# A change to a kernel

A Trainium2 kernel in Tile for eight cores. Each change is traced through the code before it is run; then its result is given, and at the end why.

## The inputs

From the reference program:

~~~python
D_MODEL = 1024
BATCH = 1
SEQ = 2048
DEPTH = 1
D_MIX = D_MODEL
HEAD_DIM = 64
W_A = D_MIX // 4
W_B = D_MIX // 4
W_C = D_MIX - W_A - W_B
N_HEADS_A = W_A // HEAD_DIM
N_Q_HEADS = W_C // HEAD_DIM
GQA_GROUP = 4
N_KV_HEADS = N_Q_HEADS // GQA_GROUP
KV_W = N_KV_HEADS * HEAD_DIM
CHUNK = 128
CONV_WIDTH = 31
CONV_PAD = CONV_WIDTH // 2
WINDOW = 128
BLOCK = 128
N_BUCKETS = 32
MAX_DISTANCE = 128
LN_EPS = 1e-5
NEG_INF = -1e30
DEEPNORM_ALPHA = (2 * DEPTH) ** 0.25
DEEPNORM_BETA = (8 * DEPTH) ** -0.25
SPLITS = (W_A, W_A, W_A,
          W_B, W_B, W_B,
          W_C, KV_W, KV_W, W_C)
D_IN = 3 * W_A + 3 * W_B + 2 * W_C + 2 * KV_W
kernel_name = 'hybrid_gmlp_conformer_swa_deepnorm'
_drawn_inputs = setup_float32
def setup_float32(seed: int = 0) -> dict:
    key = jax.random.key(0)
    ks = jax.random.split(key, 20)
    f32 = jnp.float32
    nrm = lambda k, shape: jax.random.normal(k, shape, f32)
    return {
        'x': nrm(ks[0], (BATCH, SEQ, D_MODEL)),
        'ln_in_g': 1.0 + 0.05 * nrm(ks[1], (D_MODEL,)),
        'ln_in_b': 0.02 * nrm(ks[2], (D_MODEL,)),
        'w_in': nrm(ks[3], (DEPTH, D_MODEL, D_IN)) * D_MODEL ** -0.5,
        'gmlp_ln_g': 1.0 + 0.05 * nrm(ks[4], (DEPTH, W_A)),
        'gmlp_ln_b': 0.02 * nrm(ks[5], (DEPTH, W_A)),
        'w_spatial': nrm(ks[6], (DEPTH, N_HEADS_A, CHUNK, CHUNK)) * CHUNK ** -0.5,
        'b_spatial': 1.0 + 0.1 * nrm(ks[7], (DEPTH, N_HEADS_A, CHUNK)),
        'conv_w': nrm(ks[8], (DEPTH, CONV_WIDTH, W_B)) * CONV_WIDTH ** -0.5,
        'conv_b': 0.02 * nrm(ks[9], (DEPTH, W_B)),
        'conv_ln_g': 1.0 + 0.05 * nrm(ks[10], (DEPTH, W_B)),
        'conv_ln_b': 0.02 * nrm(ks[11], (DEPTH, W_B)),
        'attn_sink': 0.5 * nrm(ks[12], (DEPTH, N_Q_HEADS)),
        'rel_bias': 0.5 * nrm(ks[13], (N_BUCKETS, N_Q_HEADS)),
        'w_out': nrm(ks[14], (DEPTH, D_MIX, D_MODEL)) * (D_MIX ** -0.5) * DEEPNORM_BETA,
        'post_ln_g': 1.0 + 0.05 * nrm(ks[15], (DEPTH, D_MODEL)),
        'post_ln_b': 0.02 * nrm(ks[16], (DEPTH, D_MODEL)),
    }
def setup_float32(seed=0):
    import zlib
    import numpy as np
    out = dict(_drawn_inputs(seed))
    spreads = {}
    factors = {'gmlp_ln_g': 8.0,
     'gmlp_ln_b': 45.328,
     'b_spatial': 5.95,
     'conv_b': 8.0,
     'conv_ln_g': 8.0,
     'conv_ln_b': 43.067,
     'attn_sink': 64.0,
     'rel_bias': 5.396,
     'post_ln_b': 2.861}
    for name, (base, spread) in spreads.items():
        noise = np.random.default_rng([zlib.crc32(name.encode()), seed]).standard_normal(out[name].shape)
        drawn = base * np.exp(spread * noise) if base else spread * noise
        out[name] = __import__('jax').numpy.asarray(drawn.astype(out[name].dtype))
    for name, factor in factors.items():
        out[name] = (out[name] * factor).astype(out[name].dtype)
    return out
def setup_inputs():
    return {k: jnp.asarray(v).astype(jnp.bfloat16) for k, v in setup_float32(0).items()}
~~~

## The kernel

This version passes the check below.

~~~python
import contextlib
import math
import ml_dtypes
import numpy as np
import concourse.bass as bass
from concourse import mybir
from concourse.libnrt import PhysicalAddress, get_dma_mask_from_physical, logical_to_physical_core_id
F32 = mybir.dt.float32
BF = mybir.dt.bfloat16
ACT = mybir.ActivationFunctionType
OP = mybir.AluOpType
NEG = -1e30
EPS = 1e-5
ALPHA = 2.0 ** 0.25
POOL = mybir.EngineType.Pool
SP = mybir.EngineType.SP
PE_ = mybir.EngineType.PE
def input_shard_spec():
    return {"x": (None, ("core_a", "core_b", "hbm"), None)}
def _bucket(rel):
    n = abs(rel)
    if n < 8:
        b = n
    else:
        v = np.float32(np.log(np.float32(n) / np.float32(8.0))) / np.float32(math.log(128 / 8)) * np.float32(8)
        b = min(8 + int(v), 15)
    return b + (16 if rel > 0 else 0)
def kernel(tc, ins, outs):
    nc = tc.nc
    out = outs[0]
    x = ins["x"][0]
    w_in = ins["w_in"][0]
    w_out = ins["w_out"][0]
    bf = ml_dtypes.bfloat16
    ident_np = np.eye(128, dtype=np.float32)
    c_np = np.zeros((128, 672), np.float32)
    c_np[:, 288:416] = ident_np - 1.0 / 256.0
    c_np[:, 416:544] = -1.0 / 256.0
    c_np[:, 0:128] = ident_np
    c_np[:, 128:256] = ident_np[:, ::-1]
    c_np[0:64, 544:608] = ident_np[0:64, 0:64][:, ::-1]
    c_np[64:128, 608:672] = ident_np[0:64, 0:64][:, ::-1]
    c_np[:, 256:288] = np.tile(np.eye(32, dtype=np.float32), (4, 1))
    pair = np.tile(np.eye(64, dtype=np.float32) * 0.5, (2, 2))
    c32_np = np.concatenate([pair, pair * np.where(np.arange(128) < 64, 1.0, -1.0)[:, None]], axis=1).astype(np.float32)
    c32_d = nc.inline_tensor(c32_np, name="pairmat")
    c_bf = nc.inline_tensor(c_np.astype(bf), name="cmat")
    oh = np.zeros((33, 512), np.float32)
    for j in range(511):
        rel = j - 255
        if abs(rel) <= 128:
            oh[_bucket(rel), j] = 1.0
        else:
            oh[32, j] = NEG
    oh[32, 511] = NEG
    oh_d = nc.inline_tensor(oh.astype(bf), name="onehot")
    with (
        tc.sbuf_pool(name="sb", bufs=1) as sb,
        tc.sbuf_pool(name="wk", bufs=2) as wk,
        tc.psum_pool(name="ps", bufs=1) as ps,
        tc.tile_pool(name="dr", bufs=1, space=bass.MemoryType.DRAM) as dr,
    ):
        def ptile(tag, bufs, shape, dt=F32):
            return ps.tile(shape, dt, name=tag, tag=tag, bufs=bufs)
        def pA(shape, dt=F32):
            return ptile("pA", 3, shape, dt)
        mm = nc.tensor.matmul
        order = contextlib.ExitStack()
        order.enter_context(tc.manual_schedule())
        xs = sb.tile([128, 2, 1024], BF, name="xs")
        cm = sb.tile([128, 672], BF, name="cm")
        c32 = sb.tile([128, 256], F32, name="c32")
        ident = cm[:, 0:128]
        jrev = cm[:, 128:256]
        eye32 = cm[:, 256:288]
        jrev2 = cm[:, 544:672]
        oht = sb.tile([33, 512], BF, name="oht")
        rb = sb.tile([33, 8], BF, name="rb")
        sink = sb.tile([128, 8], BF, name="sink")
        vrow = sb.tile([16, 128], BF, name="vrow")
        vrow2 = sb.tile([6, 128], BF, name="vrow2")
        wl = sb.tile([8, 8, 4, 32], BF, name="wl")
        wt = sb.tile([128, 8, 2816], BF, name="wt")
        wv = w_in.rearrange("(k p) n -> p k n", p=128)
        bsr = sb.tile([128, 4, 128], BF, name="bsr")
        o128 = sb.tile([128, 64], BF, name="o128")
        nc.vector.memset(o128[:], 1.0 / 128.0)
        wsr = sb.tile([128, 4, 128], BF, name="wsr")
        gAb = sb.tile([128, 2, 256], BF, name="gAb")
        cw = ins["conv_w"][0]
        one1 = sb.tile([128, 128], BF, name="one1")
        nc.gpsimd.memset(one1[:], 1.0)
        nc.gpsimd.memset(wl[:].rearrange("u g s c -> u (g s c)").bitcast(F32), 0.0)
        nc.vector.memset(rb[32:33, :], 1.0)
        def wload(a, b):
            nc.sync.dma_start(out=wt[:, :, a:b], in_=wv[:, :, a:b])
        def frow(q, r0, nm, vr=vrow):
            a = ins[nm]
            a = a if len(a.shape) == 1 else a[0]
            n = a.shape[0] // 128
            q.dma_start(out=vr[r0:r0 + n, :], in_=a.rearrange("(k p) -> k p", p=128))
        for h in range(2):
            nc.sync.dma_start(out=xs[:, 0, h * 512:(h + 1) * 512], in_=x[0:128, h * 512:(h + 1) * 512])
        nc.sync.dma_start(out=xs[:, 1, :], in_=x[128:256, :])
        frow(nc.scalar, 0, "ln_in_g")
        frow(nc.scalar, 8, "ln_in_b")
        nc.scalar.dma_start(out=cm[:], in_=c_bf[:, :])
        nc.scalar.dma_start(out=rb[0:32, :], in_=ins["rel_bias"][:, :])
        nc.scalar.dma_start(out=oht[:], in_=oh_d[:, :])
        wload(2048, 2304)
        wload(768, 1280)
        nc.sync.dma_start(out=sink[:], in_=ins["attn_sink"][0].partition_broadcast(128))
        for s in range(4):
            nu = 8 if s < 3 else 7
            nc.sync.dma_start(out=wl[0:nu, :, s, :], in_=cw[s::4].rearrange("u (g c) -> u g c", c=32))
        zt0 = sb.tile([128, 1], F32, name="zt0")
        nc.vector.memset(zt0[:], 0.0)
        gl0 = sb.tile([128, 1], BF, name="gl0")
        nc.scalar.activation(gl0[:], zt0[:], ACT.Gelu_apprx_tanh)
        mhalf = sb.tile([128, 2], F32, name="mhalf")
        nc.gpsimd.memset(mhalf[:], -0.5)
        ones = sb.tile([128, 8], BF, name="ones")
        nc.gpsimd.memset(ones[:], 1.0 / 256.0)
        kvy = sb.tile([128, 4, 290], BF, name="kvy")
        for b in (0, 3):
            nc.gpsimd.memset(kvy[:, b, :], 0.0)
            nc.gpsimd.memset(kvy[:, b, 288:290], NEG)
        nc.gpsimd.memset(kvy[:, 1:3, 288:290], 0.0)
        halo = [kvy[:, 0, :], kvy[:, 3, :]]
        ots = [sb.tile([128, 8, 1024], BF, name="ot0")] + [sb.tile([128, 8, 512], BF, name=f"ot{c}") for c in (1, 2)]
        def rstd_of(var_ap, n, tag, eps=EPS):
            v = wk.tile([128, n], F32, name=tag + "v")
            nc.vector.tensor_scalar(v[:], var_ap, eps, None, op0=OP.add)
            r = wk.tile([128, n], F32, name=tag + "r")
            nc.gpsimd.tensor_tensor(r[:], v[:], mhalf[:, 0:n], op=OP.pow)
            return r
        def phys(arm):
            rk = arm.logical % 8
            base = arm.logical - rk
            return rk, [logical_to_physical_core_id(base + q, arm.node_id_4, trn_type="TRN2") for q in range(8)]
        def width(a, b):
            return bin(get_dma_mask_from_physical(a, b)).count("1")
        yT = sb.tile([128, 8, 256], BF, name="yT")
        with tc.collective(replica_groups=[list(range(8))], shared_outs=halo, sems=1, alternate_barrier_sems=True) as cc:
            pwu = ptile("pO", 1, [128, 128])
            def warm(n):
                for q in range(n):
                    mm(pwu[:], lhsT=one1[:], rhs=one1[:], start=True, stop=True)
            warm(40)
            warm(14)
            wload(0, 512)
            frow(nc.sync, 0, "conv_b", vrow2)
            frow(nc.sync, 2, "conv_ln_g", vrow2)
            frow(nc.sync, 4, "conv_ln_b", vrow2)
            wload(1536, 2048)
            nc.sync.dma_start(out=wsr[:], in_=ins["w_spatial"][0].rearrange("h i j -> i h j"))
            bt = sb.tile([128, 8, 512], BF, name="bt")
            bt2 = sb.tile([128, 2, 2, 448], BF, name="bt2")
            xh = sb.tile([128, 2, 1024], BF, name="xh")
            xT = sb.tile([128, 8, 256], BF, name="xT")
            mvs = []
            rs_ = []
            for i in range(2):
                st = wk.tile([128, 2, 6], F32, name="st")
                for h in range(2):
                    nc.vector.bn_stats(st[:, h, :], xs[:, i, h * 512:(h + 1) * 512])
                mv = wk.tile([128, 2], F32, name="mv")
                nc.vector.bn_aggr(mv[:], st[:])
                rs_.append(rstd_of(mv[:, 1:2], 1, "ln"))
                mvs.append(mv)
            fv = sb.tile([128, 32], F32, name="fv")
            nc.vector.tensor_scalar(xh[:, 0, :], xs[:, 0, :], mvs[0][:, 0:1], rs_[0][:, 0:1], op0=OP.subtract, op1=OP.mult)
            pv = pA([128, 16], BF)
            nc.tensor.transpose(pv[:], vrow[:], ident[0:16, 0:16])
            nc.vector.tensor_scalar(xh[:, 1, :], xs[:, 1, :], mvs[1][:, 0:1], rs_[1][:, 0:1], op0=OP.subtract, op1=OP.mult)
            nc.vector.tensor_copy(fv[:, 0:16], pv[:])
            ptd = pA([128, 4, 2, 128], BF)
            pte = pA([128, 2, 128], BF)
            pta = ptile("pS", 2, [128, 3, 2, 128], BF)
            src = [ptd[:, k] for k in range(4)] + [pte[:]] + [pta[:, k] for k in range(3)]
            for i in range(2):
                for k in (0, 5, 1, 6, 2, 7, 3, 4):
                    nc.tensor.transpose(src[k][:, i, :], xh[:, i, k * 128:(k + 1) * 128], ident)
            for k in (5, 6, 7, 0, 1, 2, 3, 4):
                o = xT[:, k, :].rearrange("p (a b) -> p a b", a=2)
                if k > 4:
                    nc.scalar.activation(o, src[k], ACT.Identity, bias=fv[:, 8 + k:9 + k], scale=fv[:, k:k + 1])
                else:
                    nc.vector.tensor_scalar(o, src[k], fv[:, k:k + 1], fv[:, 8 + k:9 + k], op0=OP.mult, op1=OP.add)
            warm(5)
            pk = pA([128, 2, 128])
            for n, k in enumerate((0, 5, 1, 2, 6, 3, 7, 4)):
                mm(pk[:].rearrange("p a b -> p (a b)"), lhsT=wt[:, k, 2048:2176], rhs=xT[:, k, :], start=(n == 0), stop=(n == 7))
            nc.scalar.copy(kvy[:, 1:3, 0:128], pk[:])
            pvv = pA([128, 2, 128])
            for i in range(2):
                for k in range(8):
                    mm(pvv[:, i, :], lhsT=xT[:, k, i * 128:(i + 1) * 128], rhs=wt[:, k, 2176:2304], start=(k == 0), stop=(k == 7))
            nc.vector.tensor_copy(kvy[:, 1:3, 128:256], pvv[:])
            def fproj(w0):
                p = pA([128, 2, 256])
                for ct in range(2):
                    for k in range(8):
                        mm(p[:, ct, :], lhsT=wt[:, k, w0 + ct * 128:w0 + ct * 128 + 128], rhs=xT[:, k, :], start=(k == 0), stop=(k == 7))
                return p
            lin = sb.tile([8, 512], BF, name="lin")
            pl = ptile("pT", 2, [8, 512])
            mm(pl[:], lhsT=rb[:], rhs=oht[:], start=True, stop=True)
            nc.scalar.copy(lin[:], pl[:])
            lind = dr.tile([8, 512], BF, name="lind")
            nc.sync.dma_start(out=lind[:], in_=lin[:])
            la = lind[:]
            y = sb.tile([128, 2, 256], BF, name="y")
            pb = fproj(1024)
            pa = fproj(768)
            nsink = sb.tile([128, 8], F32, name="nsink")
            nc.vector.tensor_scalar(nsink[:], sink[:], -1.0, None, op0=OP.mult)
            pv2 = pA([128, 6], BF)
            nc.tensor.transpose(pv2[:], vrow2[:], ident[0:6, 0:6])
            nc.vector.tensor_copy(fv[:, 16:22], pv2[:])
            gbB = sb.tile([128, 4], F32, name="gbB")
            nc.vector.tensor_scalar(gbB[:], fv[:, 18:22], 0.25 / ALPHA, None, op0=OP.mult)
            gbT = sb.tile([128, 4], F32, name="gbT")
            nc.vector.tensor_scalar(gbT[:], fv[:, 18:22], 0.5, None, op0=OP.mult)
            nsk2 = sb.tile([128, 2, 2], F32, name="nsk2")
            nsv = nsink[:].rearrange("p (g a b) -> p b a g", g=2, b=2)
            for b in range(2):
                nc.vector.tensor_copy(nsk2[64 * b:64 * b + 64], nsv[64 * b:64 * b + 64, b])
            sh2 = {}
            for a in range(2):
                for g in range(2):
                    t = sb.tile([128, 321], F32, name=f"sp{a}{g}")
                    nc.gpsimd.tensor_copy(t[:, 320:321], nsk2[:, a, g:g + 1])
                    sh2[a, g] = t
            sh = []
            for h in range(8):
                t = sb.tile([128, 385], F32, name=f"sh{h}")
                nc.gpsimd.tensor_copy(t[:, 384:385], nsink[:, h:h + 1])
                sh.append(t)
            pw = pA([128, 8, 8], BF)
            for g in range(8):
                nc.tensor.transpose(pw[:, g, :], wl[:, g].rearrange("u s c -> u (s c)"), ident[0:8, 0:8])
            wcol = sb.tile([128, 64], BF, name="wcol")
            nc.vector.tensor_scalar(wcol[:], pw[:].rearrange("p g u -> p (g u)"), 0.5, None, op0=OP.mult)
            w4 = sb.tile([128, 64, 32], BF, name="w4")
            for q in range(4):
                qs = slice(q * 16, q * 16 + 16)
                nc.gpsimd.tensor_tensor(w4[:, qs, :], wcol[:, qs].unsqueeze(2).to_broadcast([128, 16, 32]), eye32.unsqueeze(1).to_broadcast([128, 16, 32]), op=OP.mult)
            thb = wk.tile([128, 2, 256], BF, name="tha")
            nc.scalar.activation(thb[:], pb[:], ACT.Tanh, scale=0.5)
            for b, a0 in ((1, 0), (2, 240)):
                nc.vector.scalar_tensor_tensor(kvy[:, b, 256:288].rearrange("p (a b) -> p a b", a=2), thb[:, :, a0:a0 + 16], 1.0, pa[:, :, a0:a0 + 16], op0=OP.add, op1=OP.mult)
            nc.vector.scalar_tensor_tensor(y[:], thb[:], 1.0, pa[:], op0=OP.add, op1=OP.mult)
            for arm in tc.SwitchCoreId([POOL]):
                rk, ph = phys(arm)
                inc = 0
                for nb, dst, src in ((rk - 1, 0, 1), (rk + 1, 3, 2)):
                    if 0 <= nb < 8:
                        pa_ = PhysicalAddress.from_phys(ph[nb], node_id=arm.node_id_4)
                        cc.remote_dma(kvy[:, dst, :], kvy[:, src, :], remote_sem=cc.sems[0], pid=pa_.pnc, routing_id=pa_.rid,
                                      dma_engine_mask=get_dma_mask_from_physical(arm.pa.phys, ph[nb]))
                        inc += width(ph[nb], ph[rk])
                cc.wait_inc(cc.sems[0], inc, acquire=halo)
        yd = dr.tile([256, 288], BF, name="yd")
        ydv = yd[:].rearrange("(t p) n -> p t n", p=128)
        nc.sync.dma_start(out=ydv[:, :, 15:271], in_=y[:])
        nc.sync.dma_start(out=bt[:, :, 0:384], in_=bass.AP(la.tensor, la.offset, [[1, 128], [512, 8], [1, 384]]))
        nc.sync.dma_start(out=ydv[:, :, 0:15], in_=kvy[:, 3, 256:288].rearrange("p (a b) -> p a b", a=2)[:, :, 1:16])
        nc.sync.dma_start(out=ydv[:, :, 271:287], in_=kvy[:, 0, 256:288].rearrange("p (a b) -> p a b", a=2))
        for b in range(2):
            for a in range(2):
                nc.sync.dma_start(out=bt2[64 * b:64 * b + 64, a, :, 128:448], in_=bass.AP(la.tensor, la.offset + (2 * a + b) * 512 + 64, [[1, 64], [2048, 2], [1, 320]]))
        nc.sync.dma_start(out=bsr[:], in_=ins["b_spatial"][0].partition_broadcast(128))
        nc.sync.dma_start(out=gAb[:, 0, :], in_=ins["gmlp_ln_g"][0].partition_broadcast(128))
        nc.sync.dma_start(out=gAb[:, 1, :], in_=ins["gmlp_ln_b"][0].partition_broadcast(128))
        wload(512, 768)
        y4 = sb.tile([128, 8, 284], BF, name="y4")
        ya_ = yd[:]
        for s in range(4):
            nc.sync.dma_start(out=y4[32 * s:32 * s + 32], in_=bass.AP(ya_.tensor, ya_.offset + s, [[288, 32], [288 * 32, 8], [1, 284]]))
        wload(1280, 1536)
        wload(2304, 2816)
        wo = sb.tile([128, 8, 1024], BF, name="wo")
        nc.sync.dma_start(out=wo[:, 0:4, :], in_=w_out[0:512].rearrange("(k p) n -> p k n", p=128))
        nc.sync.dma_start(out=wo[0:64, 4:8, :], in_=w_out[512:768].rearrange("(k p) n -> p k n", p=64))
        nc.sync.dma_start(out=wo[64:128, 4:8, :], in_=w_out[768:1024].rearrange("(k p) n -> p k n", p=64))
        gpb = sb.tile([128, 2, 1024], BF, name="gpb")
        nc.sync.dma_start(out=gpb[:, 0, :], in_=ins["post_ln_g"][0].partition_broadcast(128))
        nc.sync.dma_start(out=gpb[:, 1, :], in_=ins["post_ln_b"][0].partition_broadcast(128))
        gp2 = sb.tile([128, 2, 512], BF, name="gp2")
        for i, nm_ in enumerate(("post_ln_g", "post_ln_b")):
            for n in range(2):
                nc.sync.dma_start(out=gp2[64 * n:64 * n + 64, i, :], in_=ins[nm_][0, n * 512:(n + 1) * 512].partition_broadcast(64))
        nc.sync.dma_start(out=c32[:], in_=c32_d[:, :])
        flg = sb.tile([128, 2], F32, name="flg")
        nc.gpsimd.tensor_copy(flg[:, 0:1], kvy[:, 0, 288:289])
        nc.gpsimd.tensor_copy(flg[:, 1:2], kvy[:, 3, 288:289])
        pu = fproj(0)
        ug = sb.tile([128, 2, 256], BF, name="ug")
        nc.scalar.activation(ug[:], pu[:], ACT.Gelu_apprx_tanh)
        pav = pA([128, 2, 256])
        av = sb.tile([128, 2, 256], BF, name="av")
        for c in range(2):
            for k in range(8):
                mm(pav[:, c, :], lhsT=xT[:, k, c * 128:(c + 1) * 128], rhs=wt[:, k, 256:512], start=(k == 0), stop=(k == 7))
        nc.scalar.activation(av[:], pav[:], ACT.Gelu_apprx_tanh)
        nc.scalar.activation(gl0[:], zt0[:], ACT.Exp)
        pws = pA([128, 4, 128], BF)
        for h in range(4):
            nc.tensor.transpose(pws[:, h, :], wsr[:, h, :], ident)
        wsT = sb.tile([128, 4, 128], BF, name="wsT")
        nc.scalar.copy(wsT[:], pws[:])
        mvA = sb.tile([128, 2, 2], F32, name="mvA")
        for c in range(2):
            st = wk.tile([128, 6], F32, name="stv")
            nc.vector.bn_stats(st[:], av[:, c, :])
            nc.vector.bn_aggr(mvA[:, c, :], st[:])
        rA = rstd_of(mvA[:, :, 1], 2, "lv")
        qT = sb.tile([128, 4, 2, 128], BF, name="qT")
        def qproj(t):
            pq = pA([128, 2, 128])
            for k in range(8):
                for g in range(2):
                    w0 = 1536 + 256 * g + 64 * t
                    mm(pq[64 * g:64 * g + 64].rearrange("p a b -> p (a b)"), lhsT=wt[:, k, w0:w0 + 64], rhs=xT[:, k, :],
                       start=(k == 0), stop=(k == 7), tile_position=(0, 64 * g), skip_group_check=True)
            nc.scalar.activation(qT[:, t, :, ::-1], pq[:], ACT.Copy, scale=0.125)
        vg = sb.tile([128, 2, 256], BF, name="vg")
        cgs = sb.tile([128, 4, 256], BF, name="cgs")
        jobs = [(0, t) for t in range(4)] + [(1, (hh, a)) for hh in range(2) for a in range(2)]
        stt = {}
        def S(j):
            c, t = jobs[j]
            W = 384 if c == 0 else 320
            nm = wk.tile([128, 2], F32, name="nm", bufs=3)
            rs = wk.tile([128, 2], F32, name="rs", bufs=3)
            p_sb = wk.tile([128, 2, 385], BF, name="p_sb", bufs=3)
            pss = []
            if c == 0:
                for g in range(2):
                    p = ptile("pS", 2, [128, 384])
                    pss.append(p)
                    mm(p[:].rearrange("p (a b) -> p a b", a=3), lhsT=qT[64 * g:64 * g + 64, t, 0, :], rhs=kvy[64 * g:64 * g + 64, 1:4, 0:128], start=True, stop=True)
                bias = [bt[:, t + 4 * g, 128:512] for g in range(2)]
                buf = [sh[t + 4 * g] for g in range(2)]
                sk = [nsink[:, t + 4 * g:t + 4 * g + 1] for g in range(2)]
            else:
                hh, a = t
                for g in range(2):
                    gs = slice(64 * g, 64 * g + 64)
                    p = ptile("pS", 2, [128, 320])
                    pss.append(p)
                    for b in range(2):
                        os_ = slice(64 * b, 64 * b + 64)
                        q_ = qT[gs, 2 * a + b, 1, 64 - 64 * hh:128 - 64 * hh]
                        tp = (64 * g, 64 * b)
                        if hh == 0:
                            mm(p[os_, 0:64], lhsT=q_, rhs=kvy[gs, 0, 0:64], start=True, stop=True, tile_position=tp, skip_group_check=True)
                            mm(p[os_, 64:320].rearrange("p (a b) -> p a b", a=2), lhsT=q_, rhs=kvy[gs, 1:3, 0:128], start=True, stop=True, tile_position=tp, skip_group_check=True)
                        else:
                            mm(p[os_, 0:128], lhsT=q_, rhs=kvy[gs, 0, 0:128], start=True, stop=True, tile_position=tp, skip_group_check=True)
                            mm(p[os_, 128:192], lhsT=q_, rhs=kvy[gs, 1, 64:128], start=True, stop=True, tile_position=tp, skip_group_check=True)
                            mm(p[os_, 192:320], lhsT=q_, rhs=kvy[gs, 2, 0:128], start=True, stop=True, tile_position=tp, skip_group_check=True)
                o = 64 - 64 * hh
                bias = [bt2[:, a, g, o:o + 320] for g in range(2)]
                buf = [sh2[a, g] for g in range(2)]
                sk = [nsk2[:, a, g:g + 1] for g in range(2)]
            for g in range(2):
                nc.vector.tensor_tensor_reduce(buf[g][:, 0:W], pss[g][:], bias[g], -1.0, sk[g], OP.add, OP.min, nm[:, g:g + 1])
                nc.scalar.activation(p_sb[:, g, 0:W + 1], buf[g][:], ACT.Exp, bias=nm[:, g:g + 1], scale=-1.0, accum_out=rs[:, g:g + 1])
            stt[j] = [p_sb, rs]
        def D(j):
            rc = wk.tile([128, 2], F32, name="rc", bufs=3)
            nc.vector.reciprocal(rc[:], stt[j][1][:])
            dg = wk.tile([128, 2, 128], BF, name="dg", bufs=3)
            for g in range(2):
                nc.vector.tensor_scalar(dg[:, g, :], jrev2 if j > 3 else jrev, rc[:, g:g + 1], None, op0=OP.mult)
            stt[j].append(dg)
        def P(j, both_act=False):
            p_sb, rs, dg = stt[j]
            pTs = wk.tile([128, 2, 3, 128], BF, name="pTs", bufs=2)
            pT = [ptile("pT", 2, [128, 3, 128]) for g in range(2)]
            k0 = (0, 128, 256) if j < 4 else (0, 64, 192)
            for g in range(2):
                for kb in range(3):
                    mm(pT[g][:, kb, :], lhsT=p_sb[:, g, k0[kb]:k0[kb] + 128], rhs=dg[:, g, :], start=True, stop=True)
            if both_act:
                nc.scalar.copy(pTs[:, 0], pT[0][:])
            else:
                nc.vector.tensor_copy(pTs[:, 0], pT[0][:])
            nc.scalar.copy(pTs[:, 1], pT[1][:])
            stt[j] = pTs
        def V(j):
            c, t = jobs[j]
            pTs = stt[j]
            po = ptile("pO", 1, [128, 128])
            for kb in range(3):
                b = 1 + kb if c == 0 else kb
                ks, r0 = slice(0, 128), 0
                if c == 1 and kb == t[0]:
                    r0 = 64 * kb
                    ks = slice(r0, r0 + 64)
                for g in range(2):
                    mm(po[64 * g:64 * g + 64, :], lhsT=kvy[ks, b, 128 + 64 * g:192 + 64 * g], rhs=pTs[ks, g, kb, :],
                       start=(kb == 0), stop=(kb == 2), tile_position=(r0, 64 * g), skip_group_check=True)
            if c == 0:
                nc.vector.scalar_tensor_tensor(yT[:, 4 + t, 0:128], po[:], 0.5 / ALPHA, cgs[:, t, 0:128], op0=OP.mult, op1=OP.mult)
            else:
                a, cs = 2 * t[1], slice(128 + 64 * t[0], 192 + 64 * t[0])
                nc.vector.scalar_tensor_tensor(yT[:, 4 + a:6 + a, cs], po[:].rearrange("p (a b) -> p a b", a=2), 0.5 / ALPHA, cgs[:, a:a + 2, cs], op0=OP.mult, op1=OP.mult)
        def cgate(t, c):
            cs = slice(c * 128, c * 128 + 128)
            pg = pA([128, 128])
            for k in range(8):
                for g in range(2):
                    w0 = 2304 + 256 * g + 64 * t
                    mm(pg[64 * g:64 * g + 64, :], lhsT=wt[:, k, w0:w0 + 64], rhs=xT[:, k, cs],
                       start=(k == 0), stop=(k == 7), tile_position=(0, 64 * g), skip_group_check=True)
            th = wk.tile([128, 128], BF, name="thg")
            nc.scalar.activation(th[:], pg[:], ACT.Tanh, scale=0.5)
            nc.vector.scalar_tensor_tensor(cgs[:, t, cs], th[:], 1.0, pg[:], op0=OP.add, op1=OP.mult)
        agT = sb.tile([128, 2, 256], BF, name="agT")
        bgT = sb.tile([128, 2, 256], BF, name="bgT")
        gu = sb.tile([128, 2, 256], BF, name="gu")
        def gate(w0, dst):
            pg = fproj(w0)
            th = wk.tile([128, 2, 256], BF, name="tha")
            nc.scalar.activation(th[:], pg[:], ACT.Tanh, scale=0.5)
            nc.vector.scalar_tensor_tensor(dst[:], th[:], 1.0, pg[:], op0=OP.add, op1=OP.mult)
        def spatial():
            psp = pA([128, 2, 256])
            for ct in range(2):
                for c in range(2):
                    for hf in range(2):
                        h = 2 * ct + hf
                        o = psp[64 * hf:64 * hf + 64, ct, c * 128:(c + 1) * 128]
                        mm(o, lhsT=vg[:, c, h * 64:(h + 1) * 64], rhs=wsT[:, h, :], start=True, stop=False, tile_position=(0, 64 * hf), skip_group_check=True)
                        mm(o, lhsT=o128[:], rhs=bsr[:, h, :], start=False, stop=True, tile_position=(0, 64 * hf), skip_group_check=True)
            nc.vector.scalar_tensor_tensor(yT[:, 0:2, :], psp[:], 0.5 / ALPHA, gu[:], op0=OP.mult, op1=OP.mult)
        cv = sb.tile([128, 2, 256], BF, name="cv")
        cc_ = sb.tile([128, 2, 256], BF, name="cc_")
        sq = sb.tile([128, 2, 256], BF, name="sq")
        dB = sb.tile([128, 2, 128], BF, name="dB")
        cn = sb.tile([128, 2, 256], BF, name="cn")
        zb = sb.tile([128, 2, 256], BF, name="zb")
        def conv():
            pc = pA([128, 2, 256])
            for ct in range(2):
                for u in range(8):
                    for i in range(4):
                        g = ct * 4 + i
                        mm(pc[32 * i:32 * i + 32, ct, :], lhsT=w4[:, g * 8 + u, :], rhs=y4[:, g, 4 * u:4 * u + 256],
                           start=(u == 0), stop=(u == 7), tile_position=(0, 32 * i), skip_group_check=True)
            for ct in range(2):
                nc.scalar.activation(cv[:, ct, :], pc[:, ct, :], ACT.Identity, bias=fv[:, 16 + ct:17 + ct])
        def bmean():
            pm = pA([128, 2, 256])
            for co in range(2):
                for ct in range(2):
                    mm(pm[:, co, :], lhsT=cm[:, 288:416] if co == ct else cm[:, 416:544], rhs=cv[:, ct, :], start=(ct == 0), stop=(ct == 1))
            nc.scalar.copy(cc_[:], pm[:])
            nc.scalar.activation(sq[:], pm[:], ACT.Square)
        def bvar():
            pvr = pA([128, 2])
            for c in range(2):
                for ct in range(2):
                    mm(pvr[:, c:c + 1], lhsT=sq[:, ct, c * 128:(c + 1) * 128], rhs=ones[:, 0:1], start=(ct == 0), stop=(ct == 1))
            rB = rstd_of(pvr[:], 2, "cvr")
            for c in range(2):
                nc.vector.tensor_scalar(dB[:, c, :], ident, rB[:, c:c + 1], None, op0=OP.mult)
        def bnorm():
            prb = pA([128, 256])
            mm(prb[:], lhsT=one1[:], rhs=dB[:].rearrange("p a b -> p (a b)"), start=True, stop=True)
            nc.vector.tensor_tensor(cn[:], cc_[:], prb[:].unsqueeze(1).to_broadcast([128, 2, 256]), op=OP.mult)
            th = wk.tile([128, 2, 256], BF, name="tha")
            for ct in range(2):
                nc.scalar.activation(th[:, ct, :], cn[:, ct, :], ACT.Tanh, scale=gbT[:, ct:ct + 1], bias=gbT[:, 2 + ct:3 + ct])
                nc.gpsimd.tensor_scalar(zb[:, ct, :], cn[:, ct, :], gbB[:, ct:ct + 1], gbB[:, 2 + ct:3 + ct], op0=OP.mult, op1=OP.add)
            nc.gpsimd.tensor_tensor(zb[:], zb[:], bgT[:], op=OP.mult)
            stt["th"] = th
        def bout():
            nc.vector.scalar_tensor_tensor(yT[:, 2:4, :], stt["th"][:], 1.0, zb[:], op0=OP.add, op1=OP.mult)
        pz = {}
        def opk(c, n, ks, stop=False):
            if (c, n) not in pz:
                pz[c, n] = pA([128, 512])
                first = True
            else:
                first = False
            for k in ks:
                mm(pz[c, n][:], lhsT=yT[:, k, c * 128:(c + 1) * 128], rhs=wo[:, k, n * 512:(n + 1) * 512], start=first, stop=(stop and k == ks[-1]), skip_group_check=True)
                first = False
        def opr(c, n):
            for k in range(4):
                mm(pz[c, n][:, k * 128:(k + 1) * 128], lhsT=xT[:, 4 * n + k, c * 128:(c + 1) * 128], rhs=ident, start=False, stop=False, skip_group_check=True)
        def op2(hh, ks, stop=False):
            first = (2, hh) not in pz
            if first:
                pz[2, hh] = pA([128, 512])
            for k in ks:
                for n in range(2):
                    mm(pz[2, hh][64 * n:64 * n + 64, :], lhsT=yT[:, k, 128 + 64 * hh:192 + 64 * hh], rhs=wo[:, k, n * 512:(n + 1) * 512],
                       start=first, stop=(stop and k == ks[-1]), tile_position=(0, 64 * n), skip_group_check=True)
                first = False
        def or2(hh):
            for k in range(4):
                for n in range(2):
                    mm(pz[2, hh][64 * n:64 * n + 64, k * 128:(k + 1) * 128], lhsT=xT[:, 4 * n + k, 128 + 64 * hh:192 + 64 * hh], rhs=ident,
                       start=False, stop=False, tile_position=(0, 64 * n), skip_group_check=True)
        zos = [sb.tile([128, 1024], BF, name="zo0")] + [sb.tile([128, 512], BF, name=f"zo{c}") for c in (1, 2)]
        eps2 = EPS / (ALPHA * ALPHA)
        def ln0():
            st = wk.tile([128, 2, 6], F32, name="stz")
            for n in range(2):
                nc.vector.bn_stats(st[:, n, :], pz[0, n][:])
            mv = wk.tile([128, 2], F32, name="mvz")
            nc.vector.bn_aggr(mv[:], st[:])
            r = rstd_of(mv[:, 1:2], 1, "lz", eps=eps2)
            nmr = wk.tile([128, 1], F32, name="nmr")
            nc.vector.scalar_tensor_tensor(nmr[:], mv[:, 0:1], -1.0, r[:], op0=OP.mult, op1=OP.mult)
            for n in range(2):
                sl = slice(n * 512, (n + 1) * 512)
                zt = wk.tile([128, 512], BF, name="zt")
                nc.scalar.activation(zt[:], pz[0, n][:], ACT.Identity, bias=nmr[:, 0:1], scale=r[:, 0:1])
                zw = wk.tile([128, 512], BF, name="zw")
                nc.vector.tensor_tensor(zw[:], zt[:], gpb[:, 0, sl], op=OP.mult)
                nc.vector.tensor_tensor(zos[0][:, sl], zw[:], gpb[:, 1, sl], op=OP.add)
        mv3 = [sb.tile([128, 3], F32, name=f"mv3{hh}") for hh in range(2)]
        for hh in range(2):
            nc.vector.memset(mv3[hh][:, 2:3], eps2)
        def stats2(hh):
            st = wk.tile([128, 6], F32, name="sty")
            nc.vector.bn_stats(st[:], pz[2, hh][:])
            nc.vector.bn_aggr(mv3[hh][:, 0:2], st[:])
        def ln2(hh):
            m3 = mv3[hh]
            pst = pA([128, 3])
            mm(pst[:, 2:3], lhsT=c32[:, 128:256], rhs=m3[:, 0:1], start=True, stop=True, skip_group_check=True)
            mm(pst[:, 0:2], lhsT=c32[:, 0:128], rhs=m3[:, 0:2], start=True, stop=False, skip_group_check=True)
            mm(pst[:, 1:2], lhsT=c32[:, 0:128], rhs=m3[:, 2:3], start=False, stop=True, skip_group_check=True)
            ms = wk.tile([128, 3], F32, name="ms")
            nc.vector.tensor_copy(ms[:], pst[:])
            va = wk.tile([128, 1], F32, name="va")
            nc.vector.scalar_tensor_tensor(va[:], ms[:, 2:3], ms[:, 2:3], ms[:, 1:2], op0=OP.mult, op1=OP.add)
            r = wk.tile([128, 1], F32, name="r2")
            nc.gpsimd.tensor_tensor(r[:], va[:], mhalf[:, 0:1], op=OP.pow)
            zu = wk.tile([128, 512], BF, name="zu")
            nc.vector.scalar_tensor_tensor(zu[:], pz[2, hh][:], ms[:, 0:1], gp2[:, 0, :], op0=OP.subtract, op1=OP.mult)
            for i in range(2):
                sl = slice(256 * i, 256 * i + 256)
                nc.vector.scalar_tensor_tensor(zos[1 + hh][:, sl], zu[:, sl], r[:, 0:1], gp2[:, 1, sl], op0=OP.mult, op1=OP.add)
        ov = out[0].rearrange("(r c p) d -> p r c d", p=128, c=2)
        def store(i, ranks, sl, src):
            if i == 0:
                nc.sync.dma_start(out=ov[:, ranks, 0, sl], in_=src[:, :, sl])
                return
            h0 = 64 * (i - 1)
            for n in range(2):
                nc.sync.dma_start(out=ov[h0:h0 + 64, ranks, 1, 512 * n + sl.start:512 * n + sl.stop], in_=src[64 * n:64 * n + 64, :, sl])
        def send(cc, i, w, sems):
            n = len(sems)
            for arm in tc.SwitchCoreId([POOL, SP]):
                rk, ph = phys(arm)
                if rk == 0:
                    if i == 0:
                        cc.wait_entry_barrier(synchronizes=[])
                    for q in range(n):
                        sl = slice(q * w, (q + 1) * w)
                        store(i, slice(0, 1), sl, zos[i][:].unsqueeze(1))
                    for q in range(n):
                        sl = slice(q * w, (q + 1) * w)
                        cc.wait_inc(sems[q], sum(width(u, ph[0]) for u in ph[1:]), acquire=[ots[i][:, 1:8, sl]])
                        store(i, slice(1, 8), sl, ots[i][:, 1:8])
                else:
                    dst = PhysicalAddress.from_phys(ph[0], node_id=arm.node_id_4)
                    for q in range(n):
                        sl = slice(q * w, (q + 1) * w)
                        cc.remote_dma(ots[i][:, rk, sl], zos[i][:, sl], remote_sem=sems[q], pid=dst.pnc, routing_id=dst.rid,
                                      dma_engine_mask=get_dma_mask_from_physical(arm.pa.phys, ph[0]))
        order.close()
        order.enter_context(tc.manual_schedule(engines={SP, PE_, POOL}))
        nc.vector.tensor_scalar(bt[:, :, 384:512], bt[:, :, 0:128], flg[:, 1:2], None, op0=OP.add)
        qproj(0)
        qproj(1)
        S(0)
        qproj(2)
        qproj(3)
        for c in range(2):
            nc.vector.tensor_scalar(vg[:, c, :], av[:, c, :], mvA[:, c, 0:1], rA[:, c:c + 1], op0=OP.subtract, op1=OP.mult)
        nc.gpsimd.tensor_tensor(vg[:], vg[:], gAb[:, 0:1, :].to_broadcast([128, 2, 256]), op=OP.mult)
        nc.gpsimd.tensor_tensor(vg[:], vg[:], gAb[:, 1:2, :].to_broadcast([128, 2, 256]), op=OP.add)
        S(1)
        D(0)
        gate(512, agT)
        nc.gpsimd.tensor_tensor(gu[:], ug[:], agT[:], op=OP.mult)
        P(0, True)
        D(1)
        nc.vector.tensor_scalar(bt2[:, :, :, 0:128], bt2[:, :, :, 320:448], flg[:, 0:1], None, op0=OP.add)
        S(2)
        conv()
        P(1)
        cgate(0, 0)
        V(0)
        bmean()
        D(2)
        S(3)
        gate(1280, bgT)
        P(2, True)
        bvar()
        cgate(1, 0)
        V(1)
        D(3)
        spatial()
        cgate(2, 0)
        bnorm()
        P(3)
        V(2)
        cgate(3, 0)
        S(4)
        cgate(0, 1)
        for n in range(2):
            opk(0, n, (0, 1))
            opr(0, n)
        V(3)
        bout()
        with tc.collective(replica_groups=[list(range(8))], shared_outs=[t[:] for t in ots], sems=5, alternate_barrier_sems=True) as cc:
            for n in range(2):
                opk(0, n, (4, 5, 6))
            for n in range(2):
                opk(0, n, (7, 2, 3), stop=True)
            D(4)
            S(5)
            cgate(1, 1)
            P(4, True)
            ln0()
            send(cc, 0, 512, cc.sems[0:2])
            V(4)
            D(5)
            S(6)
            cgate(2, 1)
            cgate(3, 1)
            P(5)
            op2(0, (0, 1, 2, 3))
            or2(0)
            V(5)
            D(6)
            S(7)
            op2(0, (4, 5, 6, 7), stop=True)
            P(6)
            stats2(0)
            op2(1, (0, 1, 2, 3))
            V(6)
            or2(1)
            D(7)
            op2(1, (4, 5))
            P(7)
            ln2(0)
            send(cc, 1, 512, cc.sems[2:3])
            V(7)
            op2(1, (6, 7), stop=True)
            stats2(1)
            ln2(1)
            send(cc, 2, 256, cc.sems[3:5])
        order.close()
~~~

## The check

Each version is built for the chip and then run in the instruction-level simulator with its race detector on. The run must end, and the outputs must be finite and agree with the reference within bounds. A version can fail by a data race, a semaphore race, a deadlock, NaN or inf, wrong values, a read of memory that it has not written, or a refusal by the build. The simulator fills memory that was never written with NaN and refuses most reads of bytes that still belong to an earlier tile. Tile gives a tile its slot at its first write; tiles of one tag take their slots in the order in which the code first writes them, while other ready work may be reordered; a deadlock over slots is found when the kernel is built. The race detector takes semaphore waits and drains, with what follows from them, as order. Queue order serves between TensorE's matmuls and transposes, except in the row-tile case below; on another engine it does not order a compute instruction's write after an earlier compute instruction's read, whatever the distance. It also counts as data races, when nothing orders them, two engines on one PSUM bank and 32-partition quadrant, reads included; two matmuls from different row tiles of one tiling mode into one bank and quadrant; and two Pool instructions in which different Q7 cores both read or both write the same 16 partitions, the cores being counted from each operand's start partition. A wait on an engine's compute instruction covers its earlier compute instructions. Most reads of SBUF or PSUM bytes last written under another tensor's name are refused, padding included.

## Change 1, to the kernel above

~~~diff
--- before.py
+++ after.py
@@ -379,16 +379,15 @@
         def P(j, both_act=False):
             p_sb, rs, dg = stt[j]
             pTs = wk.tile([128, 2, 3, 128], BF, name="pTs", bufs=2)
-            pT = [ptile("pT", 2, [128, 3, 128]) for g in range(2)]
+            pT = ptile("pT", 2, [128, 2, 3, 128], BF)
             k0 = (0, 128, 256) if j < 4 else (0, 64, 192)
             for g in range(2):
                 for kb in range(3):
-                    mm(pT[g][:, kb, :], lhsT=p_sb[:, g, k0[kb]:k0[kb] + 128], rhs=dg[:, g, :], start=True, stop=True)
+                    mm(pT[:, g, kb, :], lhsT=p_sb[:, g, k0[kb]:k0[kb] + 128], rhs=dg[:, g, :], start=True, stop=True)
             if both_act:
-                nc.scalar.copy(pTs[:, 0], pT[0][:])
+                nc.scalar.copy(pTs[:], pT[:])
             else:
-                nc.vector.tensor_copy(pTs[:, 0], pT[0][:])
-            nc.scalar.copy(pTs[:, 1], pT[1][:])
+                nc.vector.tensor_copy(pTs[:], pT[:])
             stt[j] = pTs
         def V(j):
             c, t = jobs[j]
~~~

### Trace

1. One hunk, all inside `P(j)`. `pT` changes from a list of two F32 PSUM tiles `[128, 3, 128]` to a single BF tile `[128, 2, 3, 128]`, still tag `"pT"`, bufs 2. The six matmuls now write `pT[:, g, kb, :]`. The two evacuation copies (group 0 on Vector or Scalar, group 1 always on Scalar) become one copy of all of `pTs` on one engine. No semaphore, DMA, SBUF shape or caller changes.

2. Size. Old tile: 3·128·4 = 1536 bytes per partition, one bank, two per call. New tile: 2·3·128·2 = 1536 bytes, one bank, one per call. Tag `"pT"` also holds `pl`, `[8, 512]` F32 = 2048 bytes, so the slot is one bank anyway. Banks: pA 3 + pO 1 + pS 2 + pT 2 = 8, as before. Each matmul output is 128 columns at byte offset (3g+kb)·256, so the last runs 1280 to 1536, within one bank.

3. Slot order. `pl` takes the first pT slot. Before, each P took both slots; now P(0) takes one, P(1) the next, P(2) waits for release of P(0)'s tile. That tile's last reader is the Scalar copy in P(0), which precedes P(2) and depends only on P(0)'s matmuls. P(7) waits on P(5)'s Vector copy, earlier in the same way. No cycle over slots appears.

4. Does `start=True` on six matmuls in one bank destroy earlier blocks? The Trainium skill's PSUM page says that the flag clears written bits over the bank and leaves the data. Each of the six is a complete group with start and stop, and nothing adds later. Block (0,0) keeps its data when block (1,2) is written, so values survive.

5. Races. All six matmuls use K = 128 rows (`p_sb[:, g, ...]` has 128 partitions, as does `dg`), hence one full row tile, with queue order between them. One engine reads the bank after all six through tracked dependencies: Scalar for j = 0, 2, 4 and Vector for j = 1, 3, 5, 6, 7. Having both groups in one bank would matter with two readers, but now there is only one, so there is no Scalar/Vector pair on that bank.

6. Reads of `pTs`. The copy shape `[128, 2, 3, 128]` matches on both sides and covers g = 0 and 1. `V(j)` reads `pTs[ks, g, kb, :]`, all written. `pTs` is BF already, so rounding to bf16 one step earlier gives the same stored value: the fp32 product reaches bf16 either way. Each output column has one nonzero term, because `dg` is a scaled reversal. Values therefore hold if the write is accepted as bf16.

7. Is the write legal? `pT` is now BF and the instruction is `mm = nc.tensor.matmul`, with `lhsT=p_sb` (BF) and `rhs=dg` (BF), and no transpose argument. The PSUM page of the Trainium skill gives TensorE's write as fp32 on trn2, except transposes, which write the input dtype uncast; bf16 results from ordinary matmuls belong to a later chip. Other BF PSUM tiles in the code are `pv`, `ptd`, `pte`, `pta`, `pv2`, `pw`, `pws`: every one is written by `nc.tensor.transpose`. Every plain `mm` target (`pk`, `pvv`, `fproj`'s `p`, `pl`, `pq`, `pss`, `po`, `pg`, `psp`, `pc`, `pm`, `pvr`, `prb`, `pz`, `pst`, `pwu`) takes the F32 default. So this is the first non-transpose matmul with a 2-byte output.

8. Could the matmul count as a transpose? Its moving operand is `dg`, made by `tensor_scalar(dg[:, g, :], jrev..., rc...)`, a reversal scaled by reciprocals, and the call is `mm(...)` with nothing selecting transpose mode. The exception for transposes does not reach it. Nothing printed widens the output or marks it as low precision on purpose.

9. The copies: Vector and Scalar reads of PSUM in any dtype at element alignment are legal, and offset 0 of a bank satisfies that. The outputs are in SBUF. These are fine.

10. Weighing: capacity, slots, bank sharing, flags and values all close. What remains is the bf16 output of an ordinary matmul in `mm(pT[:, g, kb, :], ...)`, an operand dtype not allowed on this chip. It is met when P(0) is traced, before anything runs. The builder's own check is not printed, so acceptance stays possible; in that case the run would give correct values. The forecast is a refusal by the build.

Verdict before the run: the build refuses it (chance of passing: 14 in 100).

### Result

The version was refused by the build.

~~~text
AssertionError: matmul output must be fp32 out.dtype=bfloat16
~~~

## Trying a fix

Step 7 found it: `out.dtype=bfloat16` is the BF `pT` that `mm` writes. Repair needs an fp32 tile of 3072 bytes, two banks, still evacuated by one copy. Two such slots make ten banks, so both users of tag "pT" take bufs 1.

~~~diff
--- before.py
+++ after.py
@@ -205,5 +205,5 @@
                 return p
             lin = sb.tile([8, 512], BF, name="lin")
-            pl = ptile("pT", 2, [8, 512])
+            pl = ptile("pT", 1, [8, 512])
             mm(pl[:], lhsT=rb[:], rhs=oht[:], start=True, stop=True)
             nc.scalar.copy(lin[:], pl[:])
@@ -380,5 +380,5 @@
             p_sb, rs, dg = stt[j]
             pTs = wk.tile([128, 2, 3, 128], BF, name="pTs", bufs=2)
-            pT = ptile("pT", 2, [128, 2, 3, 128], BF)
+            pT = ptile("pT", 1, [128, 2, 3, 128])
             k0 = (0, 128, 256) if j < 4 else (0, 64, 192)
             for g in range(2):
~~~

The output is fp32 again. Blocks are 512 bytes, four in the first bank and two in the second, so none crosses. Banks stay 3 + 1 + 2 + 2 = 8. Each P waits for the previous copy, as when it took both slots, so no cycle appears. The remaining risk is a refusal of a two-bank tile or of a copy over two banks; both look legal. Chance of passing: 88 in 100.

The patched version passed the check.

The run confirms that an fp32 `pT` over two banks, read by one copy, builds and passes; it was not run on a chip. The patch cures the fault for the check. It gives up the two slots that the change kept and the tile's single bank: the next `P` waits for the whole previous copy, so that overlap is lost. No other ordinary matmul in the code writes a BF tile.

## Why change 1 failed

The Trainium skill's PSUM page gives the rule that decides the case: on trn2 TensorE writes fp32 to PSUM, except transposes, which write the input dtype uncast. The builder asserts the same of an ordinary matmul. Before the change the lines were protected by the F32 default of `ptile`, which the `pT` tiles took because no dtype was passed.

On a chip. The build refuses this version, so no program exists and nothing reaches a chip.

The trace in hindsight. Step 7 decided it, and step 8 closed the transpose exception. Step 7's list of plain `mm` targets, given as every one, leaves out `pav`; that tile takes the F32 default too, so the step's conclusion stands. Step 10 left the builder's acceptance open because its check is not printed; the message settles that. The patched version passed with an F32 tile and one slot, which tests the single copy but not the BF tile with two slots of steps 3 to 6.

To carry over. When a PSUM tile is narrowed to bf16 to save a bank or a copy, check every instruction that writes it: on trn2 an ordinary matmul must write fp32, and only a transpose writes its 2-byte input dtype.
